# Modulation and norm vector loads of the output-projection phase: their semaphores, and the order of the activation queue's setup work

A Trainium2 kernel in raw Bass, reviewed for correctness before it was run.

## The reference

~~~python
import math
import jax, jax.numpy as jnp
from jax import lax
import numpy as np
D_MODEL = 1024
BATCH = 1
SEQ = 1024
DEPTH = 2
GRID_W = 64
CTX_LEN = 256
N_MIXERS = 3
HEAD_DIM = 64
ROT_FREQS = HEAD_DIM // 4
ROPE_THETA = 10000.0
Q_BLOCK = 128
DIFF_HEADS = D_MODEL // (2 * HEAD_DIM)
DIFF_V_DIM = 2 * HEAD_DIM
SWA_Q_HEADS = D_MODEL // HEAD_DIM
SWA_KV_HEADS = 4
SWA_GROUP = SWA_Q_HEADS // SWA_KV_HEADS
WINDOW = 128
FOURIER_GROUPS = 4
FOURIER_GROUP_DIM = D_MODEL // FOURIER_GROUPS
N_GROUPS = 4
EXPERTS_PER_GROUP = 8
N_EXPERTS = N_GROUPS * EXPERTS_PER_GROUP
TOP_K = 2
D_EXPERT = 512
MOE_BLOCK = 128
EPS = 1e-6
NEG_INF = -1e30
kernel_name = 'hybrid_diffusion_trunk_diffattn_swa_fnet_hmoe'
def _rmsnorm(x, g):
    x32 = x.astype(jnp.float32)
    y = x32 * lax.rsqrt(jnp.mean(x32 * x32, axis=-1, keepdims=True) + EPS)
    return (y * g.astype(jnp.float32)).astype(x.dtype)
def _modulate(h, shift, scale):
    return h * (1 + scale) + shift
def _rope_tables(rows):
    row = jnp.repeat(jnp.arange(rows, dtype=jnp.float32), GRID_W)
    col = jnp.tile(jnp.arange(GRID_W, dtype=jnp.float32), rows)
    inv = ROPE_THETA ** (-jnp.arange(ROT_FREQS, dtype=jnp.float32) / ROT_FREQS)
    ang = jnp.stack([row[:, None] * inv, col[:, None] * inv], axis=1)
    return jnp.cos(ang), jnp.sin(ang)
def _apply_rope(x, cs, sn):
    shp = x.shape
    xr = x.reshape(shp[0], shp[1], -1, 2, 2, ROT_FREQS).astype(jnp.float32)
    x1, x2 = xr[..., 0, :], xr[..., 1, :]
    c, s = cs[None, :, None], sn[None, :, None]
    out = jnp.stack([x1 * c - x2 * s, x2 * c + x1 * s], axis=-2)
    return out.reshape(shp).astype(x.dtype)
def _diff_attention(h, hc, wqkv, wo, q_g, k_g, lq1, lk1, lq2, lk2, sub_g, lam_init, cs, sn, need_ctx):
    def project(u):
        b, n, _ = u.shape
        q, k, v = jnp.split(u @ wqkv, 3, axis=-1)
        q = _rmsnorm(q.reshape(b, n, DIFF_HEADS, 2, HEAD_DIM), q_g)
        k = _rmsnorm(k.reshape(b, n, DIFF_HEADS, 2, HEAD_DIM), k_g)
        return q, k, v.reshape(b, n, DIFF_HEADS, DIFF_V_DIM)
    q, k, v = project(h)
    q, k = _apply_rope(q, cs, sn), _apply_rope(k, cs, sn)
    qc, kc, vc = project(hc)
    f32 = jnp.float32
    lam = (jnp.exp(jnp.sum(lq1.astype(f32) * lk1.astype(f32)))
           - jnp.exp(jnp.sum(lq2.astype(f32) * lk2.astype(f32))) + lam_init)
    scale = HEAD_DIM ** -0.5
    def attend(qb, kk, vv):
        s = jnp.einsum('bqhmd,bkhmd->bhmqk', qb, kk).astype(f32) * scale
        p = jax.nn.softmax(s, axis=-1)
        a = p[:, :, 0] - lam * p[:, :, 1]
        return jnp.einsum('bhqk,bkhe->bqhe', a.astype(vv.dtype), vv)
    def finish(o):
        o = _rmsnorm(o, sub_g) * (1 - lam_init)
        return o.reshape(o.shape[0], o.shape[1], -1) @ wo
    b, n = h.shape[:2]
    nblk = n // Q_BLOCK
    k_all = jnp.concatenate([k, kc], axis=1)
    v_all = jnp.concatenate([v, vc], axis=1)
    qb = q.reshape(b, nblk, Q_BLOCK, DIFF_HEADS, 2, HEAD_DIM).swapaxes(0, 1)
    o = lax.map(lambda blk: attend(blk, k_all, v_all), qb)
    o = o.swapaxes(0, 1).reshape(b, n, DIFF_HEADS, DIFF_V_DIM)
    y = finish(o)
    yc = finish(attend(qc, kc, vc)) if need_ctx else None
    return y, yc
def _swa_sink_attention(h, hc, wqkv, wo, q_g, k_g, sink, cs, sn, need_ctx):
    nq, nk = SWA_Q_HEADS * HEAD_DIM, SWA_KV_HEADS * HEAD_DIM
    def project(u):
        b, n, _ = u.shape
        qkv = u @ wqkv
        q = qkv[..., :nq].reshape(b, n, SWA_KV_HEADS, SWA_GROUP, HEAD_DIM)
        k = qkv[..., nq:nq + nk].reshape(b, n, SWA_KV_HEADS, HEAD_DIM)
        v = qkv[..., nq + nk:].reshape(b, n, SWA_KV_HEADS, HEAD_DIM)
        return _rmsnorm(q, q_g), _rmsnorm(k, k_g), v
    q, k, v = project(h)
    q, k = _apply_rope(q, cs, sn), _apply_rope(k, cs, sn)
    qc, kc, vc = project(hc)
    f32 = jnp.float32
    scale = HEAD_DIM ** -0.5
    sink_l = sink.astype(f32).reshape(SWA_KV_HEADS, SWA_GROUP)[None, :, :, None, None]
    def sink_softmax(s):
        sk = jnp.broadcast_to(sink_l, s.shape[:-1] + (1,))
        return jax.nn.softmax(jnp.concatenate([s, sk], axis=-1), axis=-1)[..., :-1]
    b, n = h.shape[:2]
    nblk = n // Q_BLOCK
    span = Q_BLOCK + 2 * WINDOW
    pad = ((0, 0), (WINDOW, WINDOW), (0, 0), (0, 0))
    kp, vp = jnp.pad(k, pad), jnp.pad(v, pad)
    rel = jnp.arange(span)[None, :] - WINDOW - jnp.arange(Q_BLOCK)[:, None]
    band = jnp.abs(rel) <= WINDOW
    def block(bi):
        start = bi * Q_BLOCK
        qb = lax.dynamic_slice_in_dim(q, start, Q_BLOCK, axis=1)
        kb = lax.dynamic_slice_in_dim(kp, start, span, axis=1)
        vb = lax.dynamic_slice_in_dim(vp, start, span, axis=1)
        kpos = start - WINDOW + jnp.arange(span)
        valid = band & ((kpos >= 0) & (kpos < n))[None, :]
        s_loc = jnp.einsum('bqhgd,bkhd->bhgqk', qb, kb).astype(f32) * scale
        s_loc = jnp.where(valid, s_loc, NEG_INF)
        s_ctx = jnp.einsum('bqhgd,bkhd->bhgqk', qb, kc).astype(f32) * scale
        p = sink_softmax(jnp.concatenate([s_loc, s_ctx], axis=-1)).astype(v.dtype)
        return (jnp.einsum('bhgqk,bkhd->bqhgd', p[..., :span], vb)
                + jnp.einsum('bhgqk,bkhd->bqhgd', p[..., span:], vc))
    o = lax.map(block, jnp.arange(nblk))
    y = o.swapaxes(0, 1).reshape(b, n, nq) @ wo
    yc = None
    if need_ctx:
        s = jnp.einsum('bqhgd,bkhd->bhgqk', qc, kc).astype(f32) * scale
        p = sink_softmax(s).astype(vc.dtype)
        oc = jnp.einsum('bhgqk,bkhd->bqhgd', p, vc)
        yc = oc.reshape(oc.shape[0], oc.shape[1], nq) @ wo
    return y, yc
def _fourier_mix(h, hc, wo, need_ctx):
    def mix(u):
        b, n, _ = u.shape
        ug = u.astype(jnp.float32).reshape(b, n, FOURIER_GROUPS, FOURIER_GROUP_DIM)
        f = jnp.fft.fft2(ug, axes=(1, 3), norm='ortho').real
        return f.reshape(b, n, D_MODEL).astype(u.dtype) @ wo
    y = mix(h)
    yc = mix(hc) if need_ctx else None
    return y, yc
def _hier_moe(h, w_r1, b_r1, w_r2, b_r2, w13, w2):
    n_tok, d = h.shape
    f32 = jnp.float32
    rows = jnp.arange(n_tok)
    p_grp = jax.nn.softmax((h @ w_r1).astype(f32) + b_r1.astype(f32), axis=-1)
    grp = jnp.argmax(p_grp, axis=-1)
    pg = p_grp[rows, grp]
    logits2 = jnp.einsum('nd,gde->nge', h, w_r2).astype(f32) + b_r2.astype(f32)
    p_in = jax.nn.softmax(logits2[rows, grp], axis=-1)
    top_p, top_j = lax.top_k(p_in, TOP_K)
    top_p = top_p / jnp.sum(top_p, axis=-1, keepdims=True)
    expert = grp[:, None] * EXPERTS_PER_GROUP + top_j
    wts = pg[:, None] * top_p
    n_asg = n_tok * TOP_K
    e_flat = expert.reshape(-1)
    t_flat = jnp.repeat(rows, TOP_K)
    w_flat = wts.reshape(-1)
    order = jnp.argsort(e_flat)
    e_s, t_s, w_s = e_flat[order], t_flat[order], w_flat[order]
    counts = jnp.bincount(e_flat, length=N_EXPERTS)
    starts = jnp.cumsum(counts) - counts
    padded = ((counts + MOE_BLOCK - 1) // MOE_BLOCK) * MOE_BLOCK
    pend = jnp.cumsum(padded)
    pstarts = pend - padded
    dest = pstarts[e_s] + jnp.arange(n_asg) - starts[e_s]
    n_blocks = (n_asg + MOE_BLOCK - 1) // MOE_BLOCK + N_EXPERTS
    n_rows = n_blocks * MOE_BLOCK
    tok_buf = jnp.zeros((n_rows,), jnp.int32).at[dest].set(t_s.astype(jnp.int32))
    wt_buf = jnp.zeros((n_rows,), f32).at[dest].set(w_s)
    blk_exp = jnp.clip(jnp.searchsorted(pend, jnp.arange(n_blocks) * MOE_BLOCK, side='right'), 0, N_EXPERTS - 1)
    def expert_block(args):
        tok, e = args
        gu = h[tok] @ w13[e]
        g, u = jnp.split(gu, 2, axis=-1)
        return (jax.nn.silu(g) * u) @ w2[e]
    ys = lax.map(expert_block, (tok_buf.reshape(n_blocks, MOE_BLOCK), blk_exp))
    y = ys.reshape(n_rows, d) * wt_buf[:, None].astype(ys.dtype)
    return jnp.zeros_like(h).at[tok_buf].add(y)
def setup_inputs(seed: int = 0) -> dict:
    key = jax.random.key(seed)
    ks = iter(jax.random.split(key, 40))
    def nrm(shape, scale):
        return scale * jax.random.normal(next(ks), shape, jnp.float32)
    d = D_MODEL
    n_a = len(range(0, DEPTH, N_MIXERS))
    n_b = len(range(1, DEPTH, N_MIXERS))
    n_f = len(range(2, DEPTH, N_MIXERS))
    return {
        'x': nrm((BATCH, SEQ, d), 1.0),
        'c': nrm((BATCH, d), 1.0),
        'ctx': nrm((BATCH, CTX_LEN, d), 1.0),
        'c_ctx': nrm((d,), 1.0),
        'ada_w': nrm((DEPTH, d, 6 * d), 0.5 * d ** -0.5),
        'ada_b': nrm((DEPTH, 6 * d), 0.02),
        'norm1_g': 1.0 + nrm((DEPTH, d), 0.05),
        'norm2_g': 1.0 + nrm((DEPTH, d), 0.05),
        'a_wqkv': nrm((n_a, d, 3 * DIFF_HEADS * 2 * HEAD_DIM), d ** -0.5),
        'a_wo': nrm((n_a, DIFF_HEADS * DIFF_V_DIM, d), (DIFF_HEADS * DIFF_V_DIM) ** -0.5),
        'a_q_norm': 1.0 + nrm((n_a, HEAD_DIM), 0.05),
        'a_k_norm': 1.0 + nrm((n_a, HEAD_DIM), 0.05),
        'a_lambda_q1': nrm((n_a, HEAD_DIM), 0.1),
        'a_lambda_k1': nrm((n_a, HEAD_DIM), 0.1),
        'a_lambda_q2': nrm((n_a, HEAD_DIM), 0.1),
        'a_lambda_k2': nrm((n_a, HEAD_DIM), 0.1),
        'a_subln_g': 1.0 + nrm((n_a, DIFF_V_DIM), 0.05),
        'b_wqkv': nrm((n_b, d, (SWA_Q_HEADS + 2 * SWA_KV_HEADS) * HEAD_DIM), d ** -0.5),
        'b_wo': nrm((n_b, SWA_Q_HEADS * HEAD_DIM, d), (SWA_Q_HEADS * HEAD_DIM) ** -0.5),
        'b_q_norm': 1.0 + nrm((n_b, HEAD_DIM), 0.05),
        'b_k_norm': 1.0 + nrm((n_b, HEAD_DIM), 0.05),
        'b_sink': nrm((n_b, SWA_Q_HEADS), 0.5),
        'f_wo': nrm((n_f, d, d), d ** -0.5),
        'r_w1': nrm((DEPTH, d, N_GROUPS), d ** -0.5),
        'r_b1': nrm((DEPTH, N_GROUPS), 0.01),
        'r_w2': nrm((DEPTH, N_GROUPS, d, EXPERTS_PER_GROUP), d ** -0.5),
        'r_b2': nrm((DEPTH, N_GROUPS, EXPERTS_PER_GROUP), 0.01),
        'e_w13': nrm((DEPTH, N_EXPERTS, d, 2 * D_EXPERT), d ** -0.5),
        'e_w2': nrm((DEPTH, N_EXPERTS, D_EXPERT, d), D_EXPERT ** -0.5),
    }
def reference(x, c, ctx, c_ctx, ada_w, ada_b, norm1_g, norm2_g,
              a_wqkv, a_wo, a_q_norm, a_k_norm, a_lambda_q1, a_lambda_k1, a_lambda_q2, a_lambda_k2, a_subln_g,
              b_wqkv, b_wo, b_q_norm, b_k_norm, b_sink,
              f_wo,
              r_w1, r_b1, r_w2, r_b2, e_w13, e_w2):
    b, n, d = x.shape
    rows = n // GRID_W
    cs, sn = _rope_tables(rows)
    silu_c = jax.nn.silu(c)
    silu_cc = jax.nn.silu(c_ctx)
    for i in range(DEPTH):
        kind, j = i % N_MIXERS, i // N_MIXERS
        need_ctx = i < DEPTH - 1
        sh1, sc1, g1, sh2, sc2, g2 = [m[:, None, :] for m in jnp.split(silu_c @ ada_w[i] + ada_b[i], 6, axis=-1)]
        sh1c, sc1c, g1c, sh2c, sc2c, g2c = jnp.split(silu_cc @ ada_w[i] + ada_b[i], 6, axis=-1)
        h = _modulate(_rmsnorm(x, norm1_g[i]), sh1, sc1)
        hc = _modulate(_rmsnorm(ctx, norm1_g[i]), sh1c, sc1c)
        if kind == 0:
            lam_init = 0.8 - 0.6 * math.exp(-0.3 * i)
            y, yc = _diff_attention(h, hc, a_wqkv[j], a_wo[j], a_q_norm[j], a_k_norm[j],
                                    a_lambda_q1[j], a_lambda_k1[j], a_lambda_q2[j], a_lambda_k2[j],
                                    a_subln_g[j], lam_init, cs, sn, need_ctx)
        elif kind == 1:
            y, yc = _swa_sink_attention(h, hc, b_wqkv[j], b_wo[j], b_q_norm[j], b_k_norm[j], b_sink[j],
                                        cs, sn, need_ctx)
        else:
            y, yc = _fourier_mix(h, hc, f_wo[j], need_ctx)
        x = x + g1 * y
        h2 = _modulate(_rmsnorm(x, norm2_g[i]), sh2, sc2)
        if need_ctx:
            ctx = ctx + g1c * yc
            h2c = _modulate(_rmsnorm(ctx, norm2_g[i]), sh2c, sc2c)
            tokens = jnp.concatenate([h2.reshape(-1, d), h2c.reshape(-1, d)], axis=0)
        else:
            tokens = h2.reshape(-1, d)
        out = _hier_moe(tokens, r_w1[i], r_b1[i], r_w2[i], r_b2[i], e_w13[i], e_w2[i])
        x = x + g2 * out[:b * n].reshape(b, n, d)
        if need_ctx:
            ctx = ctx + g2c * out[b * n:].reshape(ctx.shape)
    return x
_drawn_inputs = setup_inputs
def setup_inputs(seed=0):
    import zlib
    import numpy as np
    out = dict(_drawn_inputs(seed))
    spreads = {}
    factors = {'norm1_g': 4.963,
     'a_q_norm': 8.0,
     'a_k_norm': 8.0,
     'a_lambda_q1': 4.972,
     'a_lambda_q2': 8.0,
     'a_lambda_k2': 4.891,
     'a_subln_g': 3.336,
     'b_q_norm': 8.0,
     'b_k_norm': 8.0,
     'b_sink': 8.0,
     'r_b1': 8.0,
     'r_b2': 8.0}
    for name, (base, spread) in spreads.items():
        noise = np.random.default_rng([zlib.crc32(name.encode()), seed]).standard_normal(out[name].shape)
        drawn = base * np.exp(spread * noise) if base else spread * noise
        out[name] = __import__('jax').numpy.asarray(drawn.astype(out[name].dtype))
    for name, factor in factors.items():
        out[name] = (out[name] * factor).astype(out[name].dtype)
    return out
~~~

## The kernel before

This version failed with a semaphore race:

~~~text
SemaphoreRace: DVE (I-12505) waits for semaphore $191 s_bc >= 64, which can be met by Activation (I-17898) (incremented it to 16), Activation (I-17899) (incremented it to 32), Activation (I-17900) (incremented it to 48), Activation (I-17901) (incremented it to 64) and also by Activation (I-17902) (incremented it to 80), Activation (I-17903) (incremented it to 96), Activation (I-17904) (incremented it to 112), Activation (I-17905) (incremented it to 128): on hardware the wait may pass after either.
~~~

Parts that the change does not touch are left out, as marked.

~~~python
import math
import concourse.bass as bass
from concourse import mybir
F32 = mybir.dt.float32
BF16 = mybir.dt.bfloat16
F32R = mybir.dt.float32r
I32 = mybir.dt.int32
ALU = mybir.AluOpType
ACT = mybir.ActivationFunctionType
AX = mybir.AxisListType.X
P = 128
D = 1024
KD = D // P
SEQ, CTX = 1024, 256
TX, TC = SEQ // P, CTX // P
TA = TX + TC
NTOK = SEQ + CTX
HALF = 512
HD = 64
EPS = 1e-6
SCALE = HD ** -0.5
LAM_INIT = 0.8 - 0.6 * math.exp(-0.3 * 0)
NG, EPG = 4, 8
NE = NG * EPG
DE = 512
BIG = 1e30
NB_MAX = [2 * NTOK // P + NE, 2 * SEQ // P + NE]
NB_MIN = [2 * NTOK // P, 2 * SEQ // P]
NBT = NB_MAX[0] + 2
EMPTY = 1 << 20
TILES = [TA, TX]
C_ID, C_TRI, C_IOTA, C_PREV, C_NEXT = 0, 128, 256, 384, 512
C_COS, C_SIN = 640, 640 + TA * HD
C_TOK = C_SIN + TA * HD
C_END = C_TOK + TA
def build(nc, x, c, ctx, c_ctx, ada_w, ada_b, norm1_g, norm2_g, a_wqkv, a_wo, a_q_norm, a_k_norm,
# ... lines 37 to 40 left out
    def dram(name, shape):
        return nc.dram_tensor(name, shape, F32, kind="Internal").ap()
# ... lines 43 to 49 left out
    def sb(name, shape, dt=F32):
        return nc.alloc_sbuf_tensor(name, shape, dt)
# ... lines 52 to 82 left out
    class Arena:
        def __init__(self, tag, at=None):
            self.tag, self.at = tag, at or arena0_at
        def __call__(self, name, shape, dt=F32):
            size = (4 if dt != BF16 else 2) * math.prod(shape[1:])
            t = nc.alloc_sbuf_tensor_at(f"{self.tag}_{name}", shape, dt, offset=self.at)
            self.at += (size + 63) // 64 * 64
            assert self.at <= limit, (self.tag, name, self.at, limit)
            return t
    psum = nc.alloc_psum_tensor("psum", [P, 8, HALF], F32)
    def sem(name):
        return nc.alloc_semaphore(name)
# ... lines 95 to 100 left out
    class Chain:
# ... lines 102 to 107 left out
        def trips(self, eng, n, body):
# ... lines 109 to 112 left out
            with eng.Fori(0, n) as i:
                per = self.per_trip
                self.base, self.n = start + i * per, 0
                body(i)
                assert self.n == per, (self.n, per)
            self.base, self.n = start + n * per, 0
    dvec, actc, poolc = Chain("s_dve_chain"), Chain("s_act_chain"), Chain("s_pool_chain")
    def trips(eng, n, body, chain=None, links=0):
        if chain is None:
            if n == 1:
                return body(0)
            with eng.Fori(0, n) as i:
                body(i)
            return
        chain.per_trip = links
        chain.trips(eng, n, body)
    s_settled = sem("s_settled")
    def settled(eng, s, value):
        eng.wait_ge(s, value)
        if not isinstance(value, int):
            eng.sem_inc(s_settled, 1)
    s_const, s_small = sem("s_const"), sem("s_small")
    s_crow, s_ct, s_cs = sem("s_crow"), sem("s_ct"), sem("s_cs")
    s_adaw = [sem("s_adaw0"), sem("s_adaw1")]
    s_adaacc, s_adafree = sem("s_adaacc"), sem("s_adafree")
    s_adaput = [sem("s_adaput0"), sem("s_adaput1")]
    A = Arena("ada")
    crow = A("crow", [16, P])
    cs = A("cs", [P, 2, KD])
    adaw = A("w", [P, 2, KD, HALF])
    adab = A("b", [2, 2, HALF])
    adar = A("r", [2, 2, HALF])
    NCH = 6 * D // HALF
    SMALL = 0
    def sp_setup(sp):
        sp.dma_start(cst[:, :], consts).then_inc(s_const, 16)
        sp.dma_start(crow[0:8, :], c.rearrange("o (k p) -> (o k) p", p=P)).then_inc(s_crow, 16)
        sp.dma_start(crow[8:16, :], c_ctx.rearrange("(k p) -> k p", p=P)).then_inc(s_crow, 16)
        sp.sem_inc(s_adaw[0], 16)
        sp.sem_inc(s_adaw[1], 16)
        for l in range(2):
            wv = ada_w[l].rearrange("(k p) n -> p k n", p=P)
            def body(i):
                for par in range(2):
                    n = 2 * i + par
                    sp.wait_ge(s_adafree, l * NCH + n + 1)
                    sp.dma_start(adaw[:, par], wv[:, :, ds(n * HALF, HALF)]).then_inc(s_adaw[par], 16)
                    sp.dma_start(adab[:, par], ada_b[l:l + 1, ds(n * HALF, HALF)].broadcast_to([2, HALF])).then_inc(s_adaw[par], 16)
            trips(sp, NCH // 2, body)
    def act_small_loads(act):
        n = 0
        vecs = [(gains[:, 0], a_q_norm), (gains[:, 1], a_k_norm), (gains[:, 2], b_q_norm), (gains[:, 3], b_k_norm),
                (lamv[:, 0], a_lambda_q1), (lamv[:, 1], a_lambda_k1), (lamv[:, 2], a_lambda_q2),
                (lamv[:, 3], a_lambda_k2)]
        for dst, src in vecs:
            act.dma_start(dst, src.broadcast_to([P, HD])).then_inc(s_small, 16)
            n += 16
        act.dma_start(sinks[:, :], b_sink.broadcast_to([P, 16])).then_inc(s_small, 16)
        act.dma_start(subg[:, :], a_subln_g.rearrange("o e -> e o")).then_inc(s_small, 16)
        n += 32
        for l in range(2):
            act.dma_start(wrt[:, l, :, 0:NG], r_w1[l].rearrange("(k p) g -> p k g", p=P)).then_inc(s_small, 16)
            act.dma_start(brt[:, l, 0:NG], r_b1[l:l + 1, :].broadcast_to([P, NG])).then_inc(s_small, 16)
            act.dma_start(brt[:, l, NG:], r_b2[l:l + 1].rearrange("o g e -> o (g e)").broadcast_to([P, NE])).then_inc(s_small, 16)
            n += 48
            for g in range(NG):
                act.dma_start(wrt[:, l, :, NG + g * EPG:NG + (g + 1) * EPG],
                              r_w2[l, g].rearrange("(k p) e -> p k e", p=P)).then_inc(s_small, 16)
                n += 16
        return n
    n_small = 16 * (8 + 2 + 2 * (3 + NG))
    def act_setup(act):
        assert act_small_loads(act) == n_small
        act.wait_ge(s_ct, 1)
        nc.scalar.activation(cs[:, :, :], psum[:, 0, 0:16].rearrange("p (s k) -> p s k", s=2), ACT.Silu).then_inc(s_cs, 1)
        act.sem_inc(s_adaput[0], 16)
        act.sem_inc(s_adaput[1], 16)
        for l in range(2):
            def body(i):
                for par in range(2):
                    n = 2 * i + par
                    act.wait_ge(s_adafree, l * NCH + n + 3)
                    act.dma_start(mod_d[l, :, ds(n * HALF, HALF)], adar[:, par]).then_inc(s_adaput[par], 16)
            trips(act, NCH // 2, body)
        for par in range(2):
            act.wait_ge(s_adaput[par], 16 + 16 * NCH)
        act.wait_ge(s_lam, 1)
        nc.scalar.activation(lams[:, 2:4], lams[:, 0:2], ACT.Exp).then_inc(s_lam, 1)
    s_lam = sem("s_lam")
    def pe_setup(pe):
        pe.wait_ge(s_const, 16)
        pe.wait_ge(s_crow, 32)
        nc.tensor.transpose(psum[:, 0, 0:16], crow[:, :], ident[0:16, 0:16]).then_inc(s_ct, 1)
        pe.wait_ge(s_cs, 1)
        for l in range(2):
            def body(i):
                for par in range(2):
                    n = 2 * i + par
                    pe.wait_ge(s_adaw[par], 16 + 32 * (l * NCH // 2 + i + 1))
                    pe.wait_ge(s_adafree, l * NCH + n + 1)
                    for k in range(KD):
                        ins = nc.tensor.matmul(psum[0:2, 1 + par, :], cs[:, :, k], adaw[:, par, k], start=(k == 0), stop=(k == KD - 1))
                    ins.then_inc(s_adaacc, 1)
            trips(pe, NCH // 2, body)
    def dve_setup(dve):
        nc.vector.memset(ones[:, :], 1.0)
        dve.sem_inc(s_adafree, 2)
        nc.vector.memset(neghalf[:, :], -0.5)
        nc.vector.memset(blkcount[:, :], 0)
        for l in range(2):
            def body(i):
                for par in range(2):
                    n = 2 * i + par
                    dve.wait_ge(s_adaacc, l * NCH + n + 1)
                    dve.wait_ge(s_adaw[par], 16 + 32 * (l * NCH // 2 + i + 1))
                    dve.wait_ge(s_adaput[par], 16 + 16 * (l * NCH // 2 + i))
                    nc.vector.tensor_tensor(adar[:, par], psum[0:2, 1 + par, :], adab[:, par], ALU.add).then_inc(s_adafree, 1)
            trips(dve, NCH // 2, body)
        dve.wait_ge(s_const, 16)
        nc.vector.tensor_copy(ident_h[:, :], ident)
        dvec.link(dve, nc.vector.memset(mask_h[:, :, :, :], 0.0))
        nc.vector.tensor_copy(mask_h[:, 0, 0], cst[:, C_PREV:C_PREV + P])
        nc.vector.tensor_copy(mask_h[:, 1, 1], cst[:, C_NEXT:C_NEXT + P])
        dve.wait_ge(s_small, n_small)
        nc.vector.tensor_scalar(negsink[:, :], sinks[:, :], -1.0, None, ALU.mult)
        dvec.link(dve, nc.vector.tensor_scalar(subg[:, :], subg[:, :], 1.0 - LAM_INIT, None, ALU.mult))
        dvec.link(dve, nc.vector.tensor_tensor(lamw[:, :, :], lamv[:, 0:4:2], lamv[:, 1:4:2], ALU.mult))
        nc.vector.reduce_sum(lams[:, 0:2], lamw[:, :, :], AX).then_inc(s_lam, 1)
        dve.wait_ge(s_lam, 2)
        dvec.link(dve, nc.vector.tensor_tensor(neglam[:, :], lams[:, 3:4], lams[:, 2:3], ALU.subtract))
        dvec.link(dve, nc.vector.tensor_scalar(neglam[:, :], neglam[:, :], -LAM_INIT, None, ALU.add))
    s_cols, s_colt = sem("s_cols"), sem("s_colt")
    s_px = [sem("s_px0"), sem("s_px1")]
    s_pxfree, s_pss, s_prs = sem("s_pxfree"), sem("s_pss"), sem("s_prs")
    s_pxn, s_ptp, s_pta, s_ptd = sem("s_pxn"), sem("s_ptp"), sem("s_pta"), sem("s_ptd")
    s_pu = sem("s_pu")
    s_pst = [sem("s_pst0"), sem("s_pst1")]
    s_pg = sem("s_pg")
    Q = Arena("act")
    V = Q("V", [P, TA, D])
    after_V = Q.at
    hT = Q("hT", [P, KD, NTOK])
    after_hT = Q.at
    A = Arena("prep", after_hT)
# ... lines 257 to 287 left out
    def sp_prep(sp, l):
        sp_cols(sp, l)
        for T0, src, nt, s, r0 in sources(l):
            if l:
                sp.wait_ge(s_pxn, T0 + 2)
                sp.dma_start(pg2[:, :], mod_d[0, s:s + 1, 5 * D:].broadcast_to([P, D])).then_inc(s_pg, 16)
            def body(i):
                for par in range(2):
                    t = 2 * i + par
                    sp.wait_ge(s_pxfree, T0 + t + 1)
                    sp.dma_start(pxt[:, par], src[ds(t * P, P), :]).then_inc(s_px[par], 16)
                    if l:
                        sp.dma_start(py2[:, par], y_d[ds(2 * r0 + t * 2 * P, 2 * P), :].rearrange("(p c) n -> p c n", c=2)).then_inc(s_px[par], 16)
# ... lines 301 to 303 left out
    def act_prep(act, l):
        for T0, src, nt, s, r0 in sources(l):
            def body(i):
                for par in range(2):
                    t = 2 * i + par
                    T = T0 + t
# ... lines 310 to 325 left out
        if l:
            for par in range(2):
                act.wait_ge(s_pst[par], 16 * (TA // 2))
    def pool_rstd(pool, dst, src, half, ready, request):
        settled(pool, *request)
        poolc.link(pool, nc.gpsimd.tensor_scalar(src, src, EPS, None, ALU.add))
        nc.gpsimd.tensor_tensor(dst, src, half, ALU.pow).then_inc(ready, 1)
    def pool_prep(pool, l):
        for T0, src, nt, s, r0 in sources(l):
            def body(i):
                for par in range(2):
                    T = T0 + 2 * i + par
# ... lines 338 to 345 left out
    def dve_prep(dve, l):
# ... lines 347 to 350 left out
        for T0, src, nt, s, r0 in sources(l):
            if l:
                dve.wait_ge(s_pg, 16 * (s + 1))
            def body(i):
                for par in range(2):
                    t = 2 * i + par
                    T = T0 + t
# ... lines 358 to 360 left out
                for par in range(2):
                    t = 2 * i + par
                    T = T0 + t
# ... lines 364 to 379 left out
    def pe_prep(pe, l):
# ... lines 381 to 384 left out
        for T0, src, nt, s, r0 in sources(l):
            def body(i):
                for par in range(2):
                    T = T0 + 2 * i + par
# ... lines 389 to 403 left out
    A = Arena("qkv", Q.at)
# ... lines 405 to 415 left out
    SECTIONS = [
# ... lines 417 to 419 left out
    WQKV = [a_wqkv[0], b_wqkv[0]]
# ... lines 421 to 437 left out
    def pe_qkv(pe, l):
        if l == 0:
            pe.sem_inc(s_qwfree, 2)
        for ntrip, nch, nt, kind, heads, U0, R0, C0 in SECTIONS[l]:
            def body(i):
                def transposes(j):
                    R = R0 + nch * nt * i + j
# ... lines 445 to 449 left out
                for ci in range(nch):
                    C = C0 + nch * i + ci
                    pe.wait_ge(s_qw[ci % 2], 16 * (C0 // 2 + i + 1))
                    for t in range(nt):
                        j = ci * nt + t
                        U = U0 + nch * nt * i + j
# ... lines 456 to 467 left out
    def act_qkv(act, l):
# ... lines 469 to 472 left out
        for ntrip, nch, nt, kind, heads, U0, R0, C0 in SECTIONS[l]:
            def body(i):
                def evac(j):
                    R = R0 + nch * nt * i + j
# ... lines 477 to 484 left out
                for j in range(nch * nt):
                    U = U0 + nch * nt * i + j
# ... lines 487 to 500 left out
    def pool_qkv(pool, l):
        settled(pool, s_rope, l + 1)
        for ntrip, nch, nt, kind, heads, U0, R0, C0 in SECTIONS[l]:
            if not heads:
                continue
            def body(i):
                which = i if l == 0 else int(kind == "kv")
                for j in range(nch * nt):
                    R = R0 + nch * nt * i + j
                    t, par = j % nt, j % 2
                    pool_rstd(pool, qrs[:, par, 0:heads], qms[:, par, 0:heads], neghalf[:, 0:heads], s_qrs, (s_qms, R + 1))
                    settled(pool, s_qxn, R + 1)
                    src = qxn[:, par, 0:heads * HD].rearrange("p (h a b f) -> p h a b f", a=2, b=2, f=16)
                    dst = qt2[:, par, 0:heads * HD].rearrange("p (h a b f) -> p h a b f", a=2, b=2, f=16)
                    for b in range(2):
                        for a in range(2):
                            o = a * 32 + b * 16
                            if isinstance(which, int):
                                sn = rope[:, which, 1, t, o:o + 16].unsqueeze(1).broadcast_to([P, heads, 16])
                            else:
                                sn = rope[:, ds(which, 1), 1, t, o:o + 16].broadcast_to([P, heads, 16])
                            ins = nc.gpsimd.tensor_tensor(dst[:, :, a, b, :], src[:, :, a, 1 - b, :], sn, ALU.mult)
                    ins.then_inc(s_qt2, 1)
            trips(pool, ntrip, body, poolc, nch * nt)
    def dve_qkv(dve, l):
        dvec.link(dve, nc.vector.tensor_scalar(gains[:, 2 * l], gains[:, 2 * l], SCALE, None, ALU.mult))
        for w in range(2):
            g = gains[:, 2 * l + w]
            gs = g.rearrange("p (a b f) -> p a b f", a=2, b=2)
            nc.vector.tensor_tensor(rope[:, w, 0], cst[:, C_COS:C_COS + TA * HD].rearrange("p (t d) -> p t d", d=HD),
                                    g.unsqueeze(1).broadcast_to([P, TA, HD]), ALU.mult)
            sn = cst[:, C_SIN:C_SIN + TA * HD].rearrange("p (t a b f) -> p t a b f", a=2, b=2, f=16)
            dst = rope[:, w, 1].rearrange("p t (a b f) -> p t a b f", a=2, b=2)
            for a in range(2):
                for b in range(2):
                    ins = nc.vector.tensor_tensor(dst[:, :, a, b, :], sn[:, :, a, b, :],
                                                  gs[:, a, 1 - b, :].unsqueeze(1).broadcast_to([P, TA, 16]), ALU.mult)
        ins.then_inc(s_rope, 1)
        dve.wait_ge(s_rope, l + 1)
        for ntrip, nch, nt, kind, heads, U0, R0, C0 in SECTIONS[l]:
            if not heads:
                continue
            def body(i):
# ... lines 544 to 550 left out
                for j in range(nch * nt):
                    R = R0 + nch * nt * i + j
# ... lines 553 to 559 left out
                    nc.vector.tensor_tensor(xn3, psum[:, par, 0:n].rearrange("p (h d) -> p h d", d=HD),
                                            qrs[:, par, 0:heads].unsqueeze(2).broadcast_to([P, heads, HD]), ALU.mult).then_inc(s_qxn, 1)
                    dve.wait_ge(s_qxn, R + 1)
                    dve.sem_inc(s_qaccfree, 1)
                    if isinstance(which, int):
                        cos = rope[:, which, 0, t].unsqueeze(1).broadcast_to([P, heads, HD])
                    else:
                        cos = rope[:, ds(which, 1), 0, t].broadcast_to([P, heads, HD])
                    t13 = qt1[:, par, 0:n].rearrange("p (h d) -> p h d", d=HD)
                    dvec.link(dve, nc.vector.tensor_tensor(t13, xn3, cos, ALU.mult))
# ... lines 570 to 583 left out
    A = Arena("att0", after_V)
    kT = A("kT", [P, 2 * KD, NTOK], F32R)
    B = Arena("att1", arena0_at + 4 * KD * D)
# ... lines 587 to 591 left out
    A = Arena("att", max(A.at, B.at))
# ... lines 593 to 607 left out
    KWID = CTX + 3 * P
# ... lines 609 to 634 left out
    PARTS = []
# ... lines 636 to 649 left out
    def sp_att(sp, l):
# ... lines 651 to 659 left out
        for pl, ntrip, t0, kinds, nblk, plan in PARTS:
            if pl != l:
                continue
            def body(i):
                for par in range(2):
# ... lines 665 to 671 left out
                    for half in range(2):
                        sp.wait_ge(s_score, 8 * (4 * pair_no(plan, i) + 2 * par + half) + 8)
                        src = qk_d[4 * half:4 * half + 4, :, :, ds(t * P, P)]
                        for rows in range(2):
                            for m in range(2):
                                sp.dma_start(aq[64 * rows:64 * rows + 64, half, m].bitcast(F32).rearrange("d u x n -> d (u x) n"),
                                             src[:, :, 64 * m:64 * m + 64, :].rearrange("u x d n -> d (u x) n")).then_inc(s_aq[half], 16)
            trips(sp, ntrip, body)
        if l:
# ... lines 681 to 852 left out
                    dve.wait_ge(s_score, 2 * (u0 + j) + m + 1 + 16)
                    if l == 0:
                        nc.vector.reduce_max(nmax[:, j % 2, m:m + 1], score, AX, negate=True).then_inc(s_nmax, 1)
                    else:
                        h = 2 * (j % 8) + m
                        dvec.link(dve, nc.vector.reduce_max(mx[:, j % 2, m:m + 1], score, AX, negate=True))
                        nc.vector.tensor_tensor(nmax[:, j % 2, m:m + 1], mx[:, j % 2, m:m + 1], negsink[:, h:h + 1], ALU.min).then_inc(s_nmax, 1)
                def weigh(j):
                    width = nblk[j // 8] * P
                    q = j % 2
                    if l:
                        dve.wait_ge(s_sinkexp, 2 * (16 * win_no(plan, i) + j) + 2)
                        dvec.link(dve, nc.vector.tensor_tensor(rden[:, q], den[:, q], es[:, q], ALU.add))
                        dvec.link(dve, nc.vector.reciprocal(rden[:, q], rden[:, q]))
                        for m in range(2):
                            p = probs(l, j, m, 0, width)
                            ins = nc.vector.tensor_scalar(p, p, rden[:, q, m:m + 1], None, ALU.mult)
                        ins.then_inc(s_mix, 1)
                        return
                    dve.wait_ge(s_exp, 2 * (u0 + j) + 2 + 2)
                    dvec.link(dve, nc.vector.reciprocal(rden[:, q, 1:2], den[:, q, 1:2]))
                    dvec.link(dve, nc.vector.scalar_tensor_tensor(coef[:, q], den[:, q, 0:1], neglam[:, 0:1], rden[:, q, 1:2], ALU.mult, ALU.mult))
                    nc.vector.scalar_tensor_tensor(mix[:, q, 0:width], probs(l, j, 1, 0, width), coef[:, q], probs(l, j, 0, 0, width), ALU.mult, ALU.add).then_inc(s_mix, 1)
                def factor(j):
                    q = j % 2
                    dvec.link(dve, nc.vector.scalar_tensor_tensor(epsum[:, q], den[:, q, 0:1], EPS, den[:, q, 0:1], ALU.mult, ALU.mult))
                    dve.wait_ge(s_sumsq, u0 + j + 1)
                    nc.vector.scalar_tensor_tensor(ssq[:, q], ssq[:, q], 1 / P, epsum[:, q], ALU.mult, ALU.add).then_inc(s_fac, 1)
                def finish(j):
                    q = j % 2
                    dve.wait_ge(s_b7, b7 + plan.use7[j, "o"] + 1)
                    if l == 0:
                        dve.wait_ge(s_facdone, u0 + j + 1)
                        nc.vector.tensor_scalar(on[:, q], psum[:, 7, 0:P], fac[:, q], None, ALU.mult).then_inc(s_b7free, 1)
                    else:
                        if j % 8 == 0:
                            dve.wait_ge(s_ost[j // 8], 16 + 16 * pair_no(plan, i))
                        for m in range(2):
                            ins = nc.vector.tensor_copy(oTs[64 * m:64 * m + 64, j // 8, j % 8, :], psum[0:HD, 7, m * P:(m + 1) * P])
                        ins.then_inc(s_b7free, 1)
                peak(0, 0)
                peak(0, 1)
                weigh(0)
                for j in range(16):
                    total = plan.blocks(j)
                    if total > 4 and l:
                        dve.wait_ge(s_b7, b7 + plan.use7[j, "b"] + 1)
                        hi = min(8, total)
                        nc.vector.tensor_copy(aT[:, j % 2, 4:hi, :], psum[:, 7, 0:(hi - 4) * P].rearrange("p (b n) -> p b n", n=P)).then_inc(s_b7free, 1)
                    if j < 15:
                        peak(j + 1, 0)
                        peak(j + 1, 1)
                    if l == 0:
                        factor(j)
                    if j < 15:
                        weigh(j + 1)
                    finish(j)
            if l == 0 and t0 == 0:
                dve.sem_inc(s_b7free, 1)
            trips(dve, ntrip, body, dvec, 16 * (3 + l))
    s_pw = [sem("s_pw0"), sem("s_pw1")]
    s_pin = [sem("s_pin0"), sem("s_pin1")]
    s_pinfree, s_y, s_x1, s_x1ss, s_x1rs, s_h, s_h2 = [sem(n) for n in ("s_pinfree", "s_y", "s_x1", "s_x1ss", "s_x1rs", "s_h", "s_h2")]
    s_h2t, s_h2ta, s_h2td, s_rl, s_rld = [sem(n) for n in ("s_h2t", "s_h2ta", "s_h2td", "s_rl", "s_rld")]
    s_x1st = [sem("s_x1st0"), sem("s_x1st1")]
    s_h2st = [sem("s_h2st0"), sem("s_h2st1")]
    s_bc, s_bcd = sem("s_bc"), sem("s_bcd")
    A = Arena("post")
    wo = A("wo", [P, KD, D])
    bc = A("bc", [P, 2, 4, D])
    oT = A("oT", [P, 2, KD, P])
    xt = A("xt", [P, 2, D])
    x1 = A("x1", [P, 2, D])
    xsq = A("sq", [P, 2, D])
    xss = A("ss", [P, 2])
    xrs = A("rs", [P, 2])
    hm = A("hm", [P, 2, D])
    h2 = A("h2", [P, 2, D])
    h2T = A("h2T", [P, 2, KD, P])
    def post_steps(eng, l, step, chain=None, links=0):
        step(0, 0)
        step(1, 1)
        def body(i):
            for par in range(2):
                step(2 * i + 2 + par, par)
        trips(eng, TX // 2 - 1, body, chain, 2 * links)
        for t in range(TX, TILES[l]):
            step(t, t % 2)
    def load_wo(sp, l):
        for n in range(2):
            sp.dma_start(wo[:, :, n * HALF:(n + 1) * HALF], [a_wo, b_wo][l][0, :, n * HALF:(n + 1) * HALF].rearrange("(k p) n -> p k n", p=P)).then_inc(s_pw[n], 16)
    def sp_post(sp, l):
        def step(t, par):
            T = TA * l + t
            if l:
                src = xs_d[ds(t * P, P), :]
            else:
                src = ctx[0, (t - TX) * P:(t - TX + 1) * P, :] if isinstance(t, int) and t >= TX else x[0, ds(t * P, P), :]
            sp.wait_ge(s_pinfree, T + 1)
            sp.dma_start(oT[:, par].rearrange("p k n -> p (k n)"), o_d[ds(t, 1)].rearrange("o p n -> p (o n)")).then_inc(s_pin[par], 16)
            sp.dma_start(xt[:, par], src).then_inc(s_pin[par], 16)
            if l == 0 and isinstance(t, int) and t == 0:
                load_wo(sp, l)
        post_steps(sp, l, step)
    def pin_count(T, par):
        return 16 * (T - par + 2)
    def pe_post(pe, l):
        def turn(T, par):
            pe.wait_ge(s_h2, T + 1)
            pe.wait_ge(s_h2ta, T + 1)
            pe.wait_ge(s_h2td, T + 1)
            for k in range(KD):
                ins = nc.tensor.transpose(psum[:, 4 + k // 4, (k % 4) * P:(k % 4 + 1) * P], h2[:, par, k * P:(k + 1) * P], ident)
            ins.then_inc(s_h2t, 1)
        def route(T, par):
            pe.wait_ge(s_h2ta, T + 2)
            pe.wait_ge(s_h2td, T + 2)
            pe.wait_ge(s_rld, T + 1)
            for k in range(KD):
                ins = nc.tensor.matmul(psum[:, 6 + par, 0:NG + NE], h2T[:, par, k, :], wrt[:, l, k, :], start=(k == 0), stop=(k == KD - 1))
            ins.then_inc(s_rl, 1)
        def step(t, par):
            T = TA * l + t
            first = isinstance(t, int) and t < 2
            pe.wait_ge(s_pin[par], pin_count(T, par))
            pe.wait_ge(s_x1, T + 1)
            for n in range(2):
                if first:
                    pe.wait_ge(s_pw[n], 16 * (l + 1))
                for k in range(KD):
                    ins = nc.tensor.matmul(psum[:, 2 * par + n, :], oT[:, par, k, :], wo[:, k, n * HALF:(n + 1) * HALF], start=(k == 0), stop=(k == KD - 1))
                if n == 0 and not first:
                    route(T - 2, par)
            ins.then_inc(s_y, 1)
            if not (first and t == 0):
                turn(T - 1, 1 - par)
        if l == 0:
            pe.sem_inc(s_pinfree, 2)
        post_steps(pe, l, step)
        T = TA * l + TILES[l]
        route(T - 2, 0)
        turn(T - 1, 1)
        route(T - 1, 1)
    def dve_post(dve, l):
        if l == 0:
            dve.sem_inc(s_x1, 2)
            dve.sem_inc(s_rld, 2)
            dve.sem_inc(s_h2td, 1)
        def upper(T, par):
            dve.wait_ge(s_h2t, T + 1)
            nc.vector.tensor_copy(h2T[:, par, 4:8, :], psum[:, 5, :].rearrange("p (b n) -> p b n", b=4)).then_inc(s_h2td, 1)
        def logit(t, par):
            T = TA * l + t
            dve.wait_ge(s_rl, T + 1)
            nc.vector.tensor_tensor(logits[:, ds(t, 1), :].rearrange("p o n -> p (o n)"), psum[:, 6 + par, 0:NG + NE], brt[:, l, :], ALU.add).then_inc(s_rld, 1)
        def step(t, par):
            T = TA * l + t
            s = int(isinstance(t, int) and t >= TX)
            begin = isinstance(t, int) and t in (0, TX)
            if begin:
                dve.wait_ge(s_bc, 64 * (1 + s + 2 * l))
                nc.vector.scalar_tensor_tensor(bc[:, s, 2], bc[:, s, 2], 1.0, bc[:, s, 3], ALU.add, ALU.mult).then_inc(s_bcd, 1)
            dve.wait_ge(s_pin[par], pin_count(T, par))
            dve.wait_ge(s_y, T + 1)
            dve.wait_ge(s_x1st[par], 8 * (T - par + 2))
            y = psum[:, 2 * par:2 * par + 2, :].rearrange("p b n -> p (b n)")
            dvec.link(dve, nc.vector.tensor_tensor(x1[:, par], y, bc[:, s, 0], ALU.mult))
            dvec.link(dve, nc.vector.tensor_tensor(x1[:, par], x1[:, par], xt[:, par], ALU.add))
            dve.sem_inc(s_x1, 1)
            dve.sem_inc(s_pinfree, 1)
            later = not (isinstance(t, int) and t == 0)
            if later:
                upper(T - 1, 1 - par)
            if begin:
                dve.wait_ge(s_bcd, 1 + s + 2 * l)
            dve.wait_ge(s_x1rs, T + 1)
            nc.vector.scalar_tensor_tensor(hm[:, par], x1[:, par], xrs[:, par:par + 1], bc[:, s, 2], ALU.mult, ALU.mult).then_inc(s_h, 1)
            if later:
                logit(t - 1, 1 - par)
        post_steps(dve, l, step, dvec, 2)
        upper(TA * l + TILES[l] - 1, 1)
        logit(TILES[l] - 1, 1)
    def act_post(act, l):
        if l == 0:
            for s in s_x1st + s_h2st:
                act.sem_inc(s, 16)
            act.sem_inc(s_h2ta, 1)
        for s in range(2 - l):
            for n, src in enumerate([mod_d[l, s:s + 1, 2 * D:3 * D], mod_d[l, s:s + 1, 3 * D:4 * D],
                                     mod_d[l, s:s + 1, 4 * D:5 * D], norm2_g[l:l + 1, :]]):
                act.dma_start(bc[:, s, n], src.broadcast_to([P, D])).then_inc(s_bc, 16)
        def lower(t, par):
            T = TA * l + t
            act.wait_ge(s_h2t, T + 1)
            nc.scalar.activation(h2T[:, par, 0:4, :], psum[:, 4, :].rearrange("p (b n) -> p b n", b=4), ACT.Copy).then_inc(s_h2ta, 1)
            act.dma_start(h2_d[ds(t * P, P), :], h2[:, par]).then_inc(s_h2st[par], 16)
        def step(t, par):
            T = TA * l + t
            act.wait_ge(s_x1, T + 3)
            nc.scalar.activation(xsq[:, par], x1[:, par], ACT.Square, scale=1 / 32, accum_out=xss[:, par:par + 1]).then_inc(s_x1ss, 1)
            act.dma_start(xs_d[ds(t * P, P), :], x1[:, par]).then_inc(s_x1st[par], 16)
            if not (isinstance(t, int) and t == 0):
                lower(t - 1, 1 - par)
        post_steps(act, l, step)
        lower(TILES[l] - 1, 1)
        for s in s_x1st + s_h2st:
            act.wait_ge(s, 16 + 16 * (TA // 2 if l == 0 else (TA + TX) // 2))
    def pool_post(pool, l):
        def step(t, par):
            T = TA * l + t
            s = int(isinstance(t, int) and t >= TX)
            pool_rstd(pool, xrs[:, par:par + 1], xss[:, par:par + 1], neghalf[:, 0:1], s_x1rs, (s_x1ss, T + 1))
            settled(pool, s_h, T + 1)
            settled(pool, s_h2st[par], 8 * (T - par + 2))
            nc.gpsimd.tensor_tensor(h2[:, par], hm[:, par], bc[:, s, 1], ALU.add).then_inc(s_h2, 1)
        post_steps(pool, l, step, poolc, 1)
    s_rt, s_rta, s_rtp, s_rtm = sem("s_rt"), sem("s_rta"), sem("s_rtp"), sem("s_rtm")
    A = Arena("route")
    rg = A("rg", [P, TA, 8, NG])
    ru = A("ru", [P, TA, 16])
    re = A("re", [P, TA, 8, NE])
    pre = A("pre", [P, TA, NE])
    tot = A("tot", [P, NE])
    er = A("er", [P, 8, NE])
    eri = A("eri", [P, 2, NE], I32)
    sli = A("sli", [P, 2, TA], I32)
    slf = A("slf", [P, 6, TA])
    cmp_ = A("cmp", [P, NBT, NE])
    ebf = A("ebf", [P, NBT])
    lane1 = A("lane1", [P, 2, TA, P])
    blk1 = A("blk1", [P, 2, TA, NBT])
    tabf = A("tabf", [P, 2, NBT])
    def dve_route(dve, l):
        nt = TILES[l]
        V_ = nc.vector
        L = lambda ins: dvec.link(dve, ins)
        def pick(val, width, eq, code, top, code_top, one):
            L(V_.reduce_max(top, val, AX))
            L(V_.tensor_tensor(eq, val, top.unsqueeze(2).broadcast_to([P, nt, width]), ALU.is_equal))
            L(V_.tensor_tensor(code, eq, iota[:, P - width:P].unsqueeze(1).broadcast_to([P, nt, width]), ALU.mult))
            L(V_.tensor_scalar(eq, eq, float(P), None, ALU.mult))
            L(V_.tensor_tensor(code, eq, code, ALU.subtract))
            L(V_.reduce_max(code_top, code, AX))
            L(V_.tensor_tensor(one, code, code_top.unsqueeze(2).broadcast_to([P, nt, width]), ALU.is_equal))
        g = lambda n: rg[:, 0:nt, n, :]
        e = lambda n: re[:, 0:nt, n, :]
        u = lambda n: ru[:, 0:nt, n]
        G = logits[:, 0:nt, 0:NG]
        pick(G, NG, g(0), g(1), u(0), u(1), g(2))
        V_.tensor_tensor(g(3), G, u(0).unsqueeze(2).broadcast_to([P, nt, NG]), ALU.subtract).then_inc(s_rt, 1)
        L(V_.tensor_scalar(g(4), g(2), BIG, -BIG, ALU.mult, ALU.add))
        for n in range(NG):
            ins = V_.tensor_tensor(e(0)[:, :, n * EPG:(n + 1) * EPG], logits[:, 0:nt, NG + n * EPG:NG + (n + 1) * EPG],
                                   g(4)[:, :, n:n + 1].broadcast_to([P, nt, EPG]), ALU.add)
        L(ins)
        pick(e(0), NE, e(3), e(4), u(2), u(3), e(1))
        L(V_.scalar_tensor_tensor(e(5), e(1), -2 * BIG, e(0), ALU.mult, ALU.add))
# ... lines 1110 to 1132 left out
        L(V_.tensor_scalar(er[:, 4], er[:, 4], float(P), None, ALU.mult))
        L(V_.tensor_tensor(cmp_[:, :, :], er[:, 3].unsqueeze(1).broadcast_to([P, NBT, NE]),
                           iota[:, 0:NBT].unsqueeze(2).broadcast_to([P, NBT, NE]), ALU.is_le))
        L(V_.reduce_sum(ebf[:, :], cmp_[:, :, :], AX))
        L(V_.tensor_scalar(ebf[:, :], ebf[:, :], float(NE - 1), None, ALU.min))
        L(V_.tensor_copy(exptab[:, :], ebf[:, :]))
        L(V_.tensor_tensor(e(7), psum[:, 0, 0:nt * NE].rearrange("p (t e) -> p t e", e=NE),
                           er[:, 4].unsqueeze(1).broadcast_to([P, nt, NE]), ALU.add))
        for q in range(2):
            L(V_.tensor_tensor(e(3), e(7), e(1 + q), ALU.mult))
# ... lines 1143 to 1188 left out
    A = Arena("moe")
# ... lines 1190 to 1351 left out
    A = Arena("last")
# ... lines 1353 to 1357 left out
    def sp_last(sp):
        sp.dma_start(fg[:, :], mod_d[1, 0:1, 5 * D:].broadcast_to([P, D])).then_inc(s_fg, 16)
        sp.sem_inc(s_fst[0], 16)
        sp.sem_inc(s_fst[1], 16)
# ... lines 1362 to 1434 left out
_INS = ["x", "c", "ctx", "c_ctx", "ada_w", "ada_b", "norm1_g", "norm2_g", "a_wqkv", "a_wo", "a_q_norm", "a_k_norm",
# ... lines 1436 to 1460 left out
def kernel(**inputs):
# ... lines 1462 to 1466 left out
    for name in _INS:
        a = np.ascontiguousarray(inputs[name])
        arrays["in_" + name] = a
        args.append(nc.dram_tensor("in_" + name, a.shape, mybir.dt.from_np(a.dtype), kind="ExternalInput").ap())
    table = constants()
    arrays["in_consts"] = table
    args.append(nc.dram_tensor("in_consts", table.shape, F32, kind="ExternalInput").ap())
    args.append(nc.dram_tensor("out", (1, SEQ, D), F32, kind="ExternalOutput").ap())
# ... lines 1475 to 1478 left out
~~~

## The change

The post-attention phase loads four broadcast rows per stream (gate, shift, scale and norm gain) into `bc`, one set for image tokens and one for context tokens. Each set now has its own completion semaphore, so the vector engine can start on image tokens as soon as their four rows have landed. In setup, the activation engine computes the SiLU of the conditioning vectors before it issues the 24 small parameter loads. The adaLN matmuls therefore need not wait behind those loads.

~~~diff
--- before.py
+++ after.py
@@ -181,11 +181,11 @@
                 n += 16
         return n
     n_small = 16 * (8 + 2 + 2 * (3 + NG))
     def act_setup(act):
-        assert act_small_loads(act) == n_small
         act.wait_ge(s_ct, 1)
         nc.scalar.activation(cs[:, :, :], psum[:, 0, 0:16].rearrange("p (s k) -> p s k", s=2), ACT.Silu).then_inc(s_cs, 1)
+        assert act_small_loads(act) == n_small
         act.sem_inc(s_adaput[0], 16)
         act.sem_inc(s_adaput[1], 16)
         for l in range(2):
             def body(i):
@@ -915,9 +915,9 @@
     s_pinfree, s_y, s_x1, s_x1ss, s_x1rs, s_h, s_h2 = [sem(n) for n in ("s_pinfree", "s_y", "s_x1", "s_x1ss", "s_x1rs", "s_h", "s_h2")]
     s_h2t, s_h2ta, s_h2td, s_rl, s_rld = [sem(n) for n in ("s_h2t", "s_h2ta", "s_h2td", "s_rl", "s_rld")]
     s_x1st = [sem("s_x1st0"), sem("s_x1st1")]
     s_h2st = [sem("s_h2st0"), sem("s_h2st1")]
-    s_bc, s_bcd = sem("s_bc"), sem("s_bcd")
+    s_bc, s_bcd = [sem("s_bc0"), sem("s_bc1")], sem("s_bcd")
     A = Arena("post")
     wo = A("wo", [P, KD, D])
     bc = A("bc", [P, 2, 4, D])
     oT = A("oT", [P, 2, KD, P])
@@ -1009,9 +1009,9 @@
             T = TA * l + t
             s = int(isinstance(t, int) and t >= TX)
             begin = isinstance(t, int) and t in (0, TX)
             if begin:
-                dve.wait_ge(s_bc, 64 * (1 + s + 2 * l))
+                dve.wait_ge(s_bc[s], 64 * (1 + l))
                 nc.vector.scalar_tensor_tensor(bc[:, s, 2], bc[:, s, 2], 1.0, bc[:, s, 3], ALU.add, ALU.mult).then_inc(s_bcd, 1)
             dve.wait_ge(s_pin[par], pin_count(T, par))
             dve.wait_ge(s_y, T + 1)
             dve.wait_ge(s_x1st[par], 8 * (T - par + 2))
@@ -1039,9 +1039,9 @@
             act.sem_inc(s_h2ta, 1)
         for s in range(2 - l):
             for n, src in enumerate([mod_d[l, s:s + 1, 2 * D:3 * D], mod_d[l, s:s + 1, 3 * D:4 * D],
                                      mod_d[l, s:s + 1, 4 * D:5 * D], norm2_g[l:l + 1, :]]):
-                act.dma_start(bc[:, s, n], src.broadcast_to([P, D])).then_inc(s_bc, 16)
+                act.dma_start(bc[:, s, n], src.broadcast_to([P, D])).then_inc(s_bc[s], 16)
         def lower(t, par):
             T = TA * l + t
             act.wait_ge(s_h2t, T + 1)
             nc.scalar.activation(h2T[:, par, 0:4, :], psum[:, 4, :].rearrange("p (b n) -> p b n", b=4), ACT.Copy).then_inc(s_h2ta, 1)
~~~

## The check

The check is the build for the chip, then a run in the instruction-level simulator with its race detector on. The run must end, and the outputs must be finite and agree with the reference within bounds. The ways it can end:

A. it passes
B. a data race: two accesses to the same memory (SBUF, PSUM or DRAM) that nothing orders, a PSUM bank conflict among them
C. a semaphore race: a wait that different increments can meet, or an increment or clear that is not ordered with a wait and can change what the wait sees
D. deadlock or hang: instructions wait on each other for ever, whether the build finds the cycle, the simulator stops, or the run times out
E. NaN or inf turns up in an output or on the way
F. wrong values: finite, but they differ from the reference by more than the check allows
G. a read of memory that was never written or still holds another tile's data, or an access out of bounds
H. the build refuses the kernel: no space, an operand or instruction that the hardware rules do not allow, or a check of the builder such as low-precision accumulation
I. the chip stops the program with an error

## The review, before the run

**The `s_bc` split.** In layer 0, `act_post` issues four DMAs for s=0 and four for s=1 with nothing between them. One shared counter could reach 64 from a mixture of both sets. The Trainium skill's DMA page gives the reason: a transfer's engines finish independently, so transfers in flight on one semaphore can fill each other's count.

Now `.then_inc(s_bc[s], 16)` gives each semaphore exactly 64 in layer 0. The wait `s_bc[s], 64 * (1 + l)` asks for 64 at t=0 (s=0) and 64 at t=TX=8 (s=1), so all four DMAs are required each time.

In layer 1, `range(2 - l)` issues only s=0. That takes `s_bc[0]` from 64 to 128, and the wait asks for 128. These increments come after `act_post(0)`, whose waits on `s_x1` depend on vector steps that follow the first `s_bc[0]` wait. They cannot meet that earlier wait.

**Other readers of `bc`.**
- The vector read of `bc[:, s, 0]` follows the wait in program order.
- The in-place update of `bc[:, s, 2]` increments `s_bcd`. The waits 1, 2 and 3 match the totals.
- Pool reads `bc[:, s, 1]` after `s_h >= T+1`, which the vector engine raises after its own wait.
- The whole post section is visible and holds no other use of `s_bc`, so the change to a list breaks no caller there.

**Setup order.**
- Act waits on `s_ct`, which comes from PE after `s_const` and `s_crow`, both fed by SP. None of these needs a small load, so no cycle appears.
- `s_small` totals 16·24 = 384 = `n_small`, and the vector engine waits for all of it before reading `sinks`, `subg` or `lamv`.
- `s_adaput` still starts at 16 after the loads are issued. The first vector write of `adar` only starts later.
- SiLU reads bank 0 while the matmuls use banks 1 and 2, and they wait for `s_cs`.

**Post phase counts.**
- `s_pin[par]`: two DMAs per tile. `pin_count` gives 32 and 64, then 192 at T=10 after 160 from layer 0. SP refills only after `s_pinfree`, which the vector engine raises after PE's `s_y`.
- `s_x1`: starts at 2. PE's T+1 frees the banks of tile T-2, and Act's T+3 means tile T is written.
- `s_h2ta` and `s_h2td`: start at 1. `turn(T)` waits until tile T-1 has left banks 4 and 5, and `route(T)` waits for both halves of `h2T`.
- `s_rld`: starts at 2, so `route(T)` waits for `logit(T-2)` on bank 6+par.
- `s_x1st`: 16 at T=0, 32 at T=2, 96 at T=10. `s_h2st` counts the same way. The final waits of 96 and 160 match.
- Chain links: the vector engine makes two per step and Pool one, so the trip totals are 4 and 2 as declared.

**Cycle check in post.** Vector `logit(T-1)` needs `route(T-1)` in PE step T+1. That needs `s_x1 >= T+2` (vector step T-1) and both evacuations of tile T-1, all earlier. The tail `route, turn, route` against `upper, logit, lower` closes.

**Buffer reuse.**
- `hm`, `h2`, `xss` and `xrs` are rewritten two tiles later, behind `s_h2t`, `s_h` and `s_x1rs`.
- `x1` also waits for its store through `s_x1st`.
- `xs_d` in layer 1 is read and rewritten at the same rows, with the read first.

**Least trust.** Among the parts that cannot be read in full are route, the expert phase, layer 1's prep and attention, and the hand-over between arenas. If the earlier race stopped the run at that wait, everything after it is untried. A similar pair of DMAs on one semaphore could sit there. The earlier message lists increments up to 128, past the 64 that was waited for. This hints that the analysis saw more than the moment of the wait, but does not prove that the run finished. One more semaphore is allocated near index 191, below the 256 on the core, of which some are reserved, though the later phases' count is hidden.

Numerics are unchanged: the edits touch only order and semaphores.

A 63%, B 8%, C 11%, D 4%, E 1%, F 8%, G 2%, H 2%, I 1%.

Forecast: A.

## The result

The version passed the check.

## Why

The decisive evidence is the pair of runs. The version before failed with a semaphore race on `s_bc >= 64`. The version after passes, and the only other edit moves the small loads in `act_setup`.

**Where the race came from.** In layer 0, `act_post` starts eight row loads with no wait between them: four with s=0, then four with s=1. With 16 each they take one shared counter to 128. The message counts the same: four increments to 64, then four more from 80 to 128. Transfers in flight finish independently, so increments of the second set could fill in for a missing part of the first. The vector engine could then form `bc[:, s, 2]` from rows that had not all landed.

**Why the split holds.** `.then_inc(s_bc[s], 16)` gives each semaphore 4 × 16 = 64 in layer 0. `dve.wait_ge(s_bc[s], 64 * (1 + l))` therefore needs all four loads of its own set. The four loads may share one semaphore here, since the wait asks for their full sum and nothing else can have raised that semaphore by then except what the threshold counts. In layer 1, `range(2 - l)` loads only s=0, `s_bc[0]` rises to 128, and the wait asks for 128.

**Why layer 1 cannot disturb layer 0.** The layer 1 loads add to the same `s_bc[0]` and rewrite the same `bc[:, 0]`.
- Activation reaches them only after `act_post(act, 0)`. Its last `lower(TILES[l] - 1, 1)` waits for `s_h2t` at 10.
- The last `turn` on PE supplies that count after `pe.wait_ge(s_h2, T + 1)`, also at 10.
- Ten `s_h2` increments mean that Pool has done all ten reads of `bc[:, s, 1]`. Each came after `s_h`, so the vector engine's reads for that tile are done too.

The layer 0 wait and all layer 0 reads of `bc` are thus ordered before the layer 1 loads.

**The moved setup loads.** SiLU needs `s_ct`, which PE raises after loads issued by SP, so it needs none of the small loads. `dve.wait_ge(s_small, n_small)` still asks for all 24 × 16 = 384. The loads are issued before Activation's loops and before `act.wait_ge(s_lam, 1)`.

**Slips that would have broken it (not run).**
- Keeping the old threshold `64 * (1 + s + 2 * l)` with the split would ask 128 of `s_bc[1]`, which never passes 64. The vector engine would hang at its first context tile.
- A wait of 64 in layer 1 would already be met by layer 0's loads, and the vector engine could read `bc` before the new rows landed.
- Suppose the small loads stood below `act.wait_ge(s_lam, 1)`. In code order Activation would stop there, ahead of the loads. The vector engine would stop at `s_small`, ahead of the `reduce_sum` that raises `s_lam`. Activation would wait for the vector engine's increment and the vector engine for Activation's loads.

**What is not settled.** No run has only one of the two edits. That the split alone removed the race follows from the code: the moved lines touch neither `s_bc` nor the order of the eight loads. The hand-over of the `post` arena from and to other phases lies in lines left out. The pass covers it in the simulator, but the mechanism cannot be quoted. No timing is shown, so whether the adaLN matmuls start earlier is open.

## On a chip

No run on a chip is shown. The Trainium skill's page "ScalarE: Activation LUTs" reports table error on silicon (up to 165 ULP measured for `exp`); nothing shown says whether the simulator reproduces such error, nor how near the expert choices in `dve_route`, which test for exact equality, lie to a tie.

## The review in hindsight

The forecast was right. The deciding step was the count per semaphore, "gives each semaphore exactly 64 in layer 0", joined with the check that layer 1's increments "cannot meet that earlier wait". Together with the 128 that the layer 1 wait asks for, they close the ways named here in which the new waits could have been met by the wrong loads.

There is one real gap. The review settled layer 1 for the semaphore but not for the memory. Its list of buffer reuse names `hm`, `h2`, `x1` and `xs_d` but not `bc`, although layer 1's loads overwrite `bc[:, 0]`, which Pool and the vector engine read for the image tiles of layer 0. Visible code closes the point: `lower(TILES[l] - 1, 1)` waits for `s_h2t`, which follows the last `s_h2`. The conclusion did not change, but the argument for `bc` was incomplete without it.

Its caution about phases after the old failure was fair. The earlier message did not show how far that run had got, and those lines could not be read.

## What to carry to other kernels

When several DMAs share a semaphore and nothing orders the later ones after the earlier ones or after the wait, a wait is safe only if its threshold is the full sum through the last of them; a partial threshold needs a semaphore of its own for each group, or such an order, for instance a wait for the first group before the second is issued. After such a split, recompute every threshold from the increments of that one semaphore, across all layers and with the groups that a later layer skips. Then check that a later round of loads is ordered after both the earlier wait and the last reader of the buffer.
